# Transformer block with windowed and forget-gate attention, MLP and normalisations

A Trainium2 kernel in raw Bass, and a series of changes to it. Each change is traced through the code, then its result is given.

The kernel records operations for five queues (sp, pe, act, dve, pool) and then replays them, one queue per engine, with explicit semaphore marks as the only order between queues. Weights stream through a ring of 6 slots, RH and RL, as high and low parts, and each product is three matmuls accumulated in PSUM. One SBUF arena is cut by hand with `at`, so buffers of different phases share bytes and every reuse needs a mark. Windowed attention events are interleaved with the gate products, whose results go through GST to DRAM; the Forget events then run eight heads of four row blocks, u = 0 to 3, from a list sorted by planned time. UH and UL hold the normalised input until the S_vb products have read them, and `free_u` marks that point for the tiles laid over them.

## The inputs

The reference program's inputs, by name, type and shape:

~~~text
x: float32 [1, 1024, 1024]
p: float32 [1, 1, 1024, 256]
g_mix: float32 [1, 1024]
w_in: float32 [1, 1024, 4360]
b_forget: float32 [1, 8]
swa_sinks: float32 [1, 8]
w_br_swa: float32 [1, 512, 1024]
w_br_fox: float32 [1, 512, 1024]
w_mix_out: float32 [1, 1024, 1024]
g_mlp: float32 [1, 1024]
w_ff1: float32 [1, 1024, 4096]
w_ff2: float32 [1, 4096, 1024]
g_ple: float32 [1, 1024]
w_ple_gate: float32 [1, 1024, 1024]
w_ple_proj: float32 [1, 256, 1024]
g_final: float32 [1024]
norm_w_2: float32 [1, 1024]
pool_in_w_2: float32 [1, 1024, 2048]
pool_group_w_2: float32 [1, 4, 256, 256]
pool_group_b_2: float32 [1, 4, 256]
pool_scale_2: float32 [1, 1024]
pool_out_w_2: float32 [1, 1024, 1024]
gla_in_w_2: float32 [0, 1024, 3088]
gla_gk_w_2: float32 [0, 16, 512]
gla_gk_b_2: float32 [0, 512]
gla_head_norm_w_2: float32 [0, 256]
gla_out_w_2: float32 [0, 1024, 1024]
final_norm_w_2: float32 [1024]
~~~

## The kernel

This version passes the check below. Parts that the changes do not touch are left out, as marked.

~~~python
from contextlib import ExitStack
import numpy as np
import concourse.bass as bass
from concourse import mybir
F32 = mybir.dt.float32
F32R = mybir.dt.float32r
ALU = mybir.AluOpType
ACT = mybir.ActivationFunctionType
AX_X = mybir.AxisListType.X
P = 128
D = 1024
NT = 8
EPS = 1e-6
FAR = 1e38
class Queue:
    def __init__(self, sem):
        self.sem, self.count, self.ops, self.met = sem, 0, [], {}
    def wait(self, *marks):
        for m in marks:
            if m is None:
                continue
            if isinstance(m, list):
# ... lines 23 to 26 left out
    def do(self, fn, *marks, signal=True):
        self.wait(*marks)
        if not signal:
            self.ops.append((fn, None, 0))
            return None
        self.count += 1
        self.ops.append((fn, self.sem, 1))
        return (self.sem, self.count)
    def run(self, eng):
        for fn, sem, n in self.ops:
            if fn is None:
                eng.wait_ge(sem, n)
            elif sem is None:
                fn(eng)
            else:
                fn(eng).then_inc(sem, n)
class DmaSem:
    def __init__(self, sem):
        self.sem, self.count = sem, 0
def build(nc, A, out):
    ctx = ExitStack()
    with ctx:
        def new_sem(name):
            return ctx.enter_context(nc.semaphore(name))
        SIZE = 212832
        arena = ctx.enter_context(nc.sbuf_tensor("arena", [P, SIZE // 4], F32))
        ARENA0 = (16481 + 31) // 32 * 32
        def at(name, off, shape, dt=F32):
            n = int(np.prod(shape[1:])) * 4
            assert off + n <= SIZE, (name, off, n)
            return nc.alloc_sbuf_tensor_at(name, list(shape), dt, offset=ARENA0 + off)
        K = 1024
        NRING = 6
        RH = at("RH", 0, [P, NRING, 1024], F32R)
        RAW = at("RAW", 24 * K, [P, NRING, 1024])
        RL = at("RL", 24 * K, [P, NRING, 1024], F32R)
        o = 48 * K
        CST = at("CST", o, [P, 4, 128])
        o += 2048
        INV = at("INV", o, [P, 4, 16])
        o += 256
        SM = at("SM", o, [P, 256])
        o += 1024
        OGB = o
        GB = at("GB", o, [P, D])
        o += 4096
        OH = o
        H = at("H", OH, [P, NT, D])
        OU = OH + 32 * K
        UH = at("UH", OU, [P, NT, D], F32R)
        UL = at("UL", OU + 32 * K, [P, NT, D], F32R)
        OX = OU + 64 * K
        ident, causal, tri, ones = (CST[:, i, :] for i in range(4))
        PS = ctx.enter_context(nc.psum_tensor("PS", [P, 8, 512], F32))
# ... lines 81 to 86 left out
        def dsem(name):
            return DmaSem(new_sem(name))
        small_at = [0]
        def small(n):
            a = small_at[0]
            small_at[0] += n
            assert small_at[0] <= 256
            return SM[:, a:a + n]
# ... lines 95 to 110 left out
        gates_d = nc.dram_tensor("gates_scratch", [16, P, D], F32, kind="Internal").ap()
        h2_d = nc.dram_tensor("h2_scratch", [P, NT, D], F32, kind="Internal").ap()
        loads = []
        def load(parts, n):
            loads.append((parts, n))
            return len(loads) - 1
        def load_k2(w, r0, c0):
            src = w[r0:r0 + 256, c0:c0 + 512].rearrange("(k p) c -> p k c", p=P)
            return load([(lambda s: s.rearrange("p (k c) -> p k c", k=2), src)], 1024)
        def load_k4(w, r0, nk, c0):
            src = w[r0:r0 + nk * P, c0:c0 + 256].rearrange("(k p) c -> p k c", p=P)
            return load([(lambda s: s[:, 0:nk * 256].rearrange("p (k c) -> p k c", k=nk), src)], nk * 256)
        class Slab:
            def __init__(self, idx, per, width):
                self.idx, self.per, self.width = idx, per, width
                self.last = per * len(idx) - 1
            def load_of(self, k):
                return self.idx[k // self.per]
            def at(self, k, c0, c1):
                need(self.load_of(min(k + 2, self.last)))
                s = self.load_of(k) % NRING
                a = (k % self.per) * self.width
                return RH[:, s, a + c0:a + c1], RL[:, s, a + c0:a + c1]
        def slab512(w, r0, c0, nk=8):
            return Slab([load_k2(w, r0 + 256 * j, c0) for j in range(nk // 2)], 2, 512)
        def slab256(w, r0, c0, nk=8):
            step = min(nk, 4)
            return Slab([load_k4(w, r0 + P * step * j, step, c0) for j in range(nk // step)], step, 256)
# ... lines 139 to 182 left out
        def split_all_but(n):
            while len(to_split) > n:
                split(to_split.pop(0))
        def need(i):
            while to_split and to_split[0] <= i:
                split(to_split.pop(0))
        freed = [None] * 8
        turn, held = [0], []
        def banks(n):
            got = []
            while len(got) < n:
                if turn[0] not in held:
                    got.append(turn[0])
                turn[0] = (turn[0] + 1) % 8
            return got
        def products(groups, ks, order="kout", release=(), between=None):
            if order == "seq" and not release:
                split_all_but(0)
            last_use = {}
            steps = [(k, g) for k in ks for g in range(len(groups))] if order == "kout" else \
                [(k, g) for g in range(len(groups)) for k in ks]
            for n, (k, g) in enumerate(steps):
                last_use[k] = n
            ends = [None] * len(groups)
            of_load = {}
            for slab in release:
                for k in ks:
                    ld = slab.load_of(k)
                    of_load[ld] = max(of_load.get(ld, 0), last_use[k])
            for n, (k, g) in enumerate(steps):
                o_ap, b, operands = groups[g]
                (sh, sl), (mh, ml), marks = operands(k)
                first, last = k == ks[0], k == ks[-1]
                if first:
                    pe.wait(freed[b])
                pe.wait(marks)
                pe.do(lambda e, o_ap=o_ap, sh=sh, mh=mh, first=first: e.matmul(o_ap, sh, mh, start=first, stop=False),
                      signal=False)
                pe.do(lambda e, o_ap=o_ap, sh=sh, ml=ml: e.matmul(o_ap, sh, ml, start=False, stop=False), signal=False)
                out_of = [ld for ld, m in of_load.items() if m == n]
                mark = pe.do(lambda e, o_ap=o_ap, sl=sl, mh=mh, last=last:
                             e.matmul(o_ap, sl, mh, start=False, stop=last), signal=last or bool(out_of))
                if last:
                    ends[g] = mark
                for ld in sorted(out_of):
                    fetch(ld + NRING, mark)
                    if order == "kout":
                        split_all_but(2)
                if between and k in between and g == len(groups) - 1:
                    between[k]()
            return ends
        def bank(b, n=512):
            return PS[:, b, 0:n]
        u_ready = [None] * NT
        def by_columns(slab, j, half, b, hi=None, lo=None, ready=None, cols=(0, 512)):
            hi, lo, ready = hi or UH, lo or UL, ready or u_ready
            t0, t1 = 512 * half + cols[0], 512 * half + cols[1]
            def operands(k):
                r = ready(k, half) if callable(ready) else ready[t0 // P:t1 // P]
                return slab.at(k, 128 * j, 128 * j + 128), (hi[:, k, t0:t1], lo[:, k, t0:t1]), \
                    [split_done[slab.load_of(k)], r]
            return (PS[:, b, cols[0]:cols[1]], b, operands)
        def by_tokens(slab, t, b, c0=0, c1=512, hi=None, lo=None, ready=None, o_ap=None):
            hi, lo = hi or UH, lo or UL
            def operands(k):
                r = ready(k, t) if callable(ready) else (ready or u_ready)[t]
                return (hi[:, k, P * t:P * t + P], lo[:, k, P * t:P * t + P]), slab.at(k, c0, c1), \
                    [split_done[slab.load_of(k)], r]
            return (bank(b, c1 - c0) if o_ap is None else o_ap, b, operands)
        ssq, rms, rst, mhalf = small(NT), small(NT), small(NT), small(1)
        mhalf_done = pool.do(lambda e: e.memset(mhalf, -0.5))
        XS = [at(f"XT{i}", OX + 4096 * i, [P, D]) for i in range(NT)]
# ... lines 255 to 264 left out
        def scaled(t, dst, src, gain, *marks):
            return dve.do(lambda e: e.scalar_tensor_tensor(out=dst, in0=src, scalar=rst[:, t:t + 1], in1=gain,
                                                           op0=ALU.mult, op1=ALU.mult), summed[t], *marks)
        def norm(t, src, gain, *marks):
            xs_m[t] = scaled(t, XS[t % len(XS)][:, :], src, gain, xs_read[t % len(XS)], *marks)
# ... lines 270 to 308 left out
        def first_sum(t):
            sum_squares(t, H[:, t, :], None, x_in[t])
        def first_norm(t):
            norm(t, H[:, t, :], GB[:, :], gb_ready)
        def first(what, t):
            return lambda: (first_sum, first_norm, to_u)["snu".index(what)](t)
        def in_turn(text):
            for v in text.split():
                first(v[0], int(v[1]))()
# ... lines 318 to 320 left out
        VB = at("VB", OH, [P, 8, NT, P], F32R)
        KD = at("KD", OX, [P, 2, 2, D], F32R)
        VA = at("VA", OX + 16 * K, [P, NT, 2, P], F32R)
        QS = at("QS", OH, [P, 4, D], F32R)
        STG = [at(f"STG{i}", OX + 40 * K + 4096 * i, [P, 2, 512], F32R) for i in range(4)]
        GST = [at(f"GST{i}", OX + 32 * K + 2048 * i, [P, 512]) for i in range(2)]
        BIAS = at("BIAS", OX + 48 * K, [P, 8, 256])
        FT = at("FT", OX + 24 * K, [P, 6, 64])
        CT = at("CT", OX + 26 * K, [P, P])
        cn_d = nc.dram_tensor("cn_scratch", [64, P], F32, kind="Internal").ap()
        qa_d, qb_d, kb_d = (nc.dram_tensor(f"{n}_scratch", [4, 2, P, D], F32, kind="Internal").ap()
# ... lines 332 to 334 left out
        def spill(dst, scale, done):
# ... lines 336 to 345 left out
            return evac
        def first_half_first(slab, between, evac):
            for hf in range(2):
                bs = banks(4)
# ... lines 350 to 382 left out
        F = small(64)
# ... lines 384 to 422 left out
        C = small(64)
# ... lines 424 to 459 left out
        def stack(dst, src, j, r, ds, *marks):
            own = slice(64 * r, 64 * r + 64)
            dma(dst[0:64, :].bitcast(F32), src[j, 0, own, :], ds, *marks)
            return dma(dst[64:P, :].bitcast(F32), src[j, 1, own, :], ds, *marks)
        def out_of(done, j):
            return [done[j, 0], done[j, 1]]
        qs_ready = [None, None]
        def load_qs(g, *marks):
            for a in range(4):
                j = 2 * g + a // 2
                qs_ready[g] = stack(QS[:, a, :], qa_d, j, a % 2, q_ds[g], out_of(qa_out, j), *marks)
        load_qs(0, x_read)
        bias_ready = dma(BIAS[:, :, :], A["c_bias"], dsem("bias"), stg_out)
        T = [at(f"T{i}", OH + (16 + 4 * i) * K, [P, D]) for i in range(2)]
        PRH, PRL = (at(f"PR{n}", OH + (24 + 4 * i) * K, [P, 2, 512], F32R) for i, n in enumerate("HL"))
        OA = [at("OA0", OX + 24 * K, [P, 2, D]), at("OA1", OX + 40 * K, [P, 2, D])]
        TMP = [at(f"TMP{i}", OGB + 2048 * i, [P, 512]) for i in range(2)]
# ... lines 477 to 479 left out
        def transposes(b, blocks, *ready):
# ... lines 481 to 484 left out
            return m
        def high_part(b, dst, w, turned, *slot_free):
            return act.do(lambda e: e.activation(dst[:, 0:w], PS[:, b, 0:w], ACT.Copy), turned, *slot_free)
        def low_part(b, dst, hi, w, high):
            freed[b] = m = dve.do(lambda e: e.tensor_tensor(dst[:, 0:w], PS[:, b, 0:w], hi[:, 0:w].bitcast(F32),
                                                            ALU.subtract), high)
            return m
        class Sum:
            def __init__(self, b, even, odd, end):
                self.b, self.i, self.end = b, n_ev[0] % 2, end
                n_ev[0] += 1
                self.jobs = [j for j in ((slice(0, 64), slice(64, P), even), (slice(64, P), slice(0, 64), odd)) if j[2]]
            def act(self):
                b, i = self.b, self.i
                for own, other, (col, dst) in self.jobs:
                    self.copied = act.do(lambda e, own=own, other=other, col=col: e.activation(
                        col(TMP[i][own, :]), col(bank(b)[other, :]), ACT.Copy), self.end, tmp_read[i])
            def dve(self, *marks):
                b, i = self.b, self.i
                for own, other, (col, dst) in self.jobs:
                    d = dve.do(lambda e, own=own, col=col, dst=dst: e.tensor_tensor(
                        dst[own], col(bank(b)[own, :]), col(TMP[i][own, :]), ALU.add), self.copied, *marks)
                freed[b] = tmp_read[i] = d
        events = []
        def plan(when, fn, *args):
            events.append((when, len(events), fn, args))
        mx, nm, es, den = (F[:, 16 * i:16 * i + 16] for i in range(4))
        scored, windows = {}, []
        class Window:
# ... lines 514 to 533 left out
            def bias(self, r):
                i, g, w, tv, b = self.i, self.g, self.w, self.tv, 4 + r
                t_free = self.t_before.turned[self.t_before.last] if self.t_before else None
                for x in range(2):
                    a = 2 * r + x
                    c = 4 * (i % 4) + a
                    self.top = freed[b] = scored[i] = dve.do(lambda e, a=a, x=x, c=c: e.tensor_tensor_reduce(
                        tv[:, a, :], PS[:, b, 256 * x:256 * x + w], BIAS[:, 4 * g + a, 256 - w:256],
                        1.0, -FAR, ALU.add, ALU.max, mx[:, c:c + 1]), self.end, bias_ready, t_free, x_read,
                                                             c_done)
            def maximum(self):
                sk, q = snk[:, 4 * self.g:4 * self.g + 4], self.q
                m = dve.do(lambda e: e.tensor_tensor(mx[:, q], mx[:, q], sk, ALU.max), self.top, sc_ready)
                self.shift = pool.do(lambda e: e.tensor_scalar(nm[:, q], mx[:, q], -1.0, None, ALU.mult), m)
                self.sink = pool.do(lambda e: e.tensor_tensor(es[:, q], sk, mx[:, q], ALU.subtract), m)
            def probs(self, r):
                tv, q = self.tv, self.q
                if r == 0:
                    self.summed.append(act.do(lambda e: e.activation(es[:, q], es[:, q], ACT.Exp), self.sink))
                for a in (2 * r, 2 * r + 1):
                    c = 4 * (self.i % 4) + a
                    m = act.do(lambda e, a=a, c=c: e.activation(tv[:, a, :], tv[:, a, :], ACT.Exp, bias=nm[:, c:c + 1],
                                                                accum_out=den[:, c:c + 1]), self.shift)
                self.summed.append(m)
            def inverse(self):
                q = self.q
                d = dve.do(lambda e: e.tensor_tensor(den[:, q], den[:, q], es[:, q], ALU.add), self.summed)
                self.rden = dve.do(lambda e: e.reciprocal(den[:, q], den[:, q]), d)
            def norm(self):
                tv, q, w = self.tv, self.q, self.w
                self.normed = pool.do(lambda e: e.tensor_tensor(tv, tv, den[:, q].unsqueeze(2).to_broadcast([P, 4, w]),
                                                                ALU.mult), self.rden, self.summed)
            def turn(self, k):
                self.turned[k] = transposes(6, [self.tv[:, a, P * k:P * k + P] for a in range(4)], self.normed)
            def split_high(self, k):
                before = self.pr_before
                slot_free = before.valued[min(k, before.last)] if before else x_read
                self.high[k] = high_part(6, PRH[:, k, :], 512, self.turned[k], slot_free)
            def split_low(self, k):
                self.low[k] = low_part(6, PRL[:, k, :], PRH[:, k, :], 512, self.high[k])
            def values(self, k):
# ... lines 575 to 578 left out
                for part, pr in enumerate((PRH, PRL)):
                    m = pe.do(lambda e, pr=pr, part=part: e.matmul(
                        bank(b), VA[:, tile, g, :], pr[:, k, :], start=(k == 0 and part == 0),
                        stop=(k == last and part == 1)), signal=(part == 1))
                self.valued[k] = m
                if k == last:
                    dst = OA[g][:, :, P * self.n:P * self.n + P]
                    view = lambda r: (lambda v: v.rearrange("p (j r c) -> p j r c", j=2, r=2)[:, :, r, :])
                    self.sum = Sum(b, (view(0), dst), (view(1), dst), m)
            def schedule(self, at):
                for r in range(2):
                    plan(at, self.scores, r)
                    plan(at + 1, self.bias, r)
                    plan(at + 2 + r, self.probs, r)
                plan(at + 1, self.maximum)
                plan(at + 4, self.inverse)
                plan(at + 4, self.norm)
                for k in range(self.last + 1):
                    plan(at + 8.5 + 2.75 * k, self.turn, k)
                    plan(at + 8.5 + 2.75 * k, self.split_high, k)
                    plan(at + 8.5 + 2.75 * k, self.split_low, k)
                    plan(at + 10.5 + 2.5 * k, self.values, k)
                plan(at + 14.5, lambda: self.sum.act())
                plan(at + 14.5, lambda: self.sum.dve(oa_free[self.g]))
                if self.i == NT - 1:
                    plan(at + 2, lambda: load_qs(1, scored[self.i]))
        gst_ds = [dsem(f"gst{i}") for i in range(2)]
        gate_stored = {}
        stored = [None] * 2
        for g in range(2):
            for n in range(NT):
                Window(NT * g + n, g, n).schedule(10 + 6.75 * (NT * g + n) + 1.5 * g)
        events.sort(key=lambda v: v[:2])
        steps = [0]
        def due(until):
            while events and events[0][0] <= until:
                _, _, fn, args = events.pop(0)
                fn(*args)
        def step():
            due(steps[0])
            steps[0] += 1
        for s in range(4):
            for j in range(4):
                bs = [2 * (j % 2), 2 * (j % 2) + 1]
                ends = products([by_columns(S_gt[s], j, h, bs[h]) for h in range(2)], range(8), "kout",
                                release=[S_gt[s]] if j == 3 else (), between={k: step for k in range(8)})
                for h in range(2):
                    g = GST[h][:, :]
                    freed[bs[h]] = m = act.do(lambda e, g=g, b=bs[h]: e.activation(g, bank(b), ACT.Copy), ends[h], stored[h])
                    gate_stored[4 * s + j, h] = stored[h] = dma(gates_d[4 * s + j, :, 512 * h:512 * h + 512], g,
                                                                gst_ds[h], m)
        due(1000)
        window_end = [(pe.sem, pe.count), (dve.sem, dve.count)]
        QK = [(at(f"Q{n}", oq, [P, D], F32R), at(f"K{n}", ok, [P, 2, D], F32R)) for n, oq, ok in (
            ("E", OX + 32 * K, OU + 56 * K), ("O", OU, OU + 4 * K), ("F", OX + 4 * K, OX + 8 * K))]
        NC = [at(f"NC{n}", on, [P, D]) for n, on in (("E", OU + 36 * K), ("O", OX + 48 * K), ("F", OX + 52 * K))]
        BAND, EYE = at("BAND", OX + 36 * K, [P, 3 * P], F32R), at("EYE", OX + 38 * K, [P, P], F32R)
        for dst, src in ((EYE[:, :], ident), (BAND[:, P:2 * P], causal)):
            act.do(lambda e, dst=dst, src=src: e.activation(dst, src, ACT.Copy), c_ready)
        for k, v in ((0, 0.0), (2, -FAR)):
            band_done = act.do(lambda e, k=k, v=v: e.activation(BAND[:, P * k:P * k + P], causal, ACT.Copy,
                                                                 bias=v, scale=0.0), c_ready)
        nc_ds = [dsem(f"nc{i}") for i in range(3)]
        qk_ds = [dsem(f"qk{i}") for i in range(3)]
        nc_in, qk_ready = {}, {}
        nc_read, qk_read = [None, window_end, window_end], [[stored], None, window_end]
        cn_v = cn_d.rearrange("(t h) c -> h t c", h=8)
        def place(h):
            return h % 2 if h else 2
        def fox_load_qk(h):
            i, j, r = place(h), h // 2, h % 2
            own = slice(64 * r, 64 * r + 64)
            marks = out_of(qb_out, j) + out_of(kb_out, j) + [qk_read[i], free_u if h else None]
            q, k = QK[i]
            stack(q, qb_d, j, r, qk_ds[i], marks)
            for part in range(2):
                for half in (slice(0, 64), slice(64, P)):
                    qk_ready[h] = dma(k[half, part, :].bitcast(F32), kb_d[j, part, own, :], qk_ds[i], marks)
        def fox_load_c(h):
            i = place(h)
            nc_in[h] = dma(NC[i].rearrange("p (t c) -> p t c", t=NT), cn_v[h].partition_broadcast(P),
                           nc_ds[i], cn_out, nc_read[i], free_u if h else None)
        free_u = None
        fox_load_qk(0)
        fox_load_c(0)
        vb_done = {}
        for t0 in (0, 4):
            bs = banks(4)
            ends = products([by_tokens(S_vb, t0 + n, bs[n]) for n in range(4)], range(8), "kout",
                            release=[S_vb] if t0 else ())
            for n in range(4):
                t, b = t0 + n, bs[n]
                v = bank(b).rearrange("p (h c) -> p h c", h=8)
                m = act.do(lambda e, t=t, v=v: e.activation(VB[:, :, t, 0:64], v, ACT.Copy), ends[n], window_end)
                freed[b] = vb_done[t] = dve.do(lambda e, t=t, v=v: e.tensor_tensor(
                    VB[:, :, t, 64:P], v, VB[:, :, t, 0:64].bitcast(F32), ALU.subtract), m)
        free_u = (pe.sem, pe.count)
        fox_load_qk(1)
        fox_load_c(1)
        OT = OU + 16 * K
        PFH, PFL = (at(f"PF{n}", OU + 40 * K + 8 * K * i, [P, 4, 512], F32R) for i, n in enumerate("HL"))
        n_turns, forgets, pf_valued = [0], {}, {}
        OB = at("OB", OX, [P, 4, D])
        ob_free = [window_end, free_u]
        FTILE = {(3, 0): 0, (3, 1): 4, (2, 0): 16, (2, 1): 8, (1, 0): 12, (1, 1): 14, (0, 0): 11, (0, 1): 19}
        TF = {k: at(f"TF{k[0]}{k[1]}", OT + v * K, [P, 256 * (k[0] + 1)]) for k, v in FTILE.items()}
        TF[5, 0], TF[5, 1] = (at(f"TF5{i}", OX + (16 + 4 * i) * K, [P, D]) for i in range(2))
        TF[4, 0], TF[4, 1] = (at(f"TF4{i}", (OX + 52 * K, OU + 12 * K)[i], [P, 768]) for i in range(2))
        fmx, fnm, fden = (small(8) for _ in range(3))
        class Forget:
            def __init__(self, i, h, u):
                self.i, self.h, self.u = i, h, u
                self.n = 256 * (u + 1)
                self.nb = 1 if u < 2 else 2
                self.slot = u + 2 if u >= 2 and h % 2 else u
                self.tiles = [TF[self.slot, par][:, :] for par in range(2)]
                self.turns = list(range(n_turns[0], n_turns[0] + u + 1))
                n_turns[0] += u + 1
                self.turned, self.high, self.low = {}, {}, {}
                self.before = forgets.get((h - (2 if u >= 2 else 1), u))
                forgets[h, u] = self
                self.end, self.top, self.shift, self.summed, self.rden, self.normed = ([None, None] for _ in range(6))
            def cols(self, par):
                c = 2 * (self.i % 4)
                return slice(c + par, c + par + 1) if self.u == 3 else slice(c, c + 2)
            def scores(self, par):
                h, u, n, nb, x = self.h, self.u, self.n, self.nb, place(self.h)
                q, kk = QK[x]
                w = n // nb
                t, sb = 2 * u + par, 2 * par
                pe.wait(freed[sb], freed[sb + 1], qk_ready[h])
                for ch in range(nb):
                    for part in range(2):
                        pe.do(lambda e, ch=ch, part=part: e.matmul(
                            PS[:, sb + ch, 0:w], q[:, P * t:P * t + P], kk[:, part, w * ch:w * ch + w],
                            start=(part == 0), stop=(part == 1 and ch < nb - 1)), signal=False)
                self.end[par] = qk_read[x] = pe.do(lambda e: e.matmul(
                    PS[:, sb + nb - 1, w - 256:w], EYE[:, :], BAND[:, P - P * par:3 * P - P * par], start=False, stop=True),
                                                   band_done)
            def bias(self, par):
                u, n, nb, x, sb = self.u, self.n, self.nb, place(self.h), 2 * par
                c = 2 * (self.i % 4) + par
                s = PS[:, sb:sb + nb, 0:n // nb]
                tv = self.tiles[par].rearrange("p (b c) -> p b c", b=nb)
                kv = NC[x][:, 0:n].rearrange("p (b c) -> p b c", b=nb)
                if self.before:
                    t_free = self.before.turned[self.before.u]
                else:
                    t_free = [window_end, nc_read[2] if self.slot == 4 else None]
                self.top[par] = freed[sb] = freed[sb + 1] = nc_read[x] = dve.do(lambda e: e.tensor_tensor_reduce(
                    tv, s, kv, 1.0, -FAR, ALU.add, ALU.max, fmx[:, c:c + 1]), self.end[par], nc_in[self.h], t_free, free_u)
            def maximum(self, par):
                cc, t = self.cols(par), 2 * self.u
                cq = C3[:, t + par:t + par + 1, self.h] if self.u == 3 else C3[:, t:t + 2, self.h]
                m = pool.do(lambda e: e.tensor_tensor(fmx[:, cc], fmx[:, cc], cq, ALU.add), self.top, c_done)
                m = pool.do(lambda e: e.tensor_tensor(fnm[:, cc], cq, fmx[:, cc], ALU.subtract), m)
                self.shift = [m if x == par or self.u < 3 else self.shift[x] for x in range(2)]
            def probs(self, par):
                c, tv = 2 * (self.i % 4) + par, self.tiles[par]
                self.summed[par] = act.do(lambda e: e.activation(tv, tv, ACT.Exp, bias=fnm[:, c:c + 1],
                                                                 accum_out=fden[:, c:c + 1]), self.shift[par])
            def inverse(self, par):
                cc = self.cols(par)
                m = dve.do(lambda e: e.reciprocal(fden[:, cc], fden[:, cc]), self.summed)
                self.rden = [m if x == par or self.u < 3 else self.rden[x] for x in range(2)]
            def norm(self, par):
                c, tv, n = 2 * (self.i % 4) + par, self.tiles[par], self.n
                self.normed[par] = pool.do(lambda e: e.tensor_tensor(tv, tv, fden[:, c:c + 1].to_broadcast([P, n]),
                                                                     ALU.mult), self.rden[par], self.summed[par])
            def turn(self, k):
                self.turned[k] = transposes(
                    4 + self.turns[k] % 2,
                    [self.tiles[par][:, P * x:P * x + P] for x in (2 * k, 2 * k + 1) for par in range(2)], self.normed)
            def split_high(self, k):
                m = self.turns[k]
                self.high[k] = high_part(4 + m % 2, PFH[:, m % 4, :], 512, self.turned[k],
                                         pf_valued[m - 4] if m >= 4 else free_u)
            def split_low(self, k):
                m = self.turns[k]
                self.low[k] = low_part(4 + m % 2, PFL[:, m % 4, :], PFH[:, m % 4, :], 512, self.high[k])
            def values(self, k):
                h, u, b, slot = self.h, self.u, 6 + self.i % 2, self.turns[k] % 4
                if k == 0:
                    pe.wait(freed[b])
                last = 2 * u + 1
                for x in (2 * k, 2 * k + 1):
                    pe.wait(self.low[k], vb_done[x])
                    for part, pr in enumerate((PFH, PFL)):
                        m = pe.do(lambda e, x=x, pr=pr, part=part: e.matmul(
                            PS[:, b, 0:256], VB[:, h, x, :], pr[:, slot, 256 * (x % 2):256 * (x % 2) + 256],
                            start=(x == 0 and part == 0), stop=(x == last and part == 1)), signal=(part == 1))
                pf_valued[self.turns[k]] = m
                if k == u:
# ... lines 772 to 774 left out
            def schedule(self, at):
                u = self.u
                score = ((1.75, 2.75), (1, 2.25), (1.25, 2), (2.25, 4))[u]
                for par in range(2):
                    top = at + (score[par] if u == 3 else score[1]) + 1.5
                    plan(at + score[par], self.scores, par)
                    plan(at + score[par] + 1.5, self.bias, par)
                    if u == 3 or par:
                        plan(top, self.maximum, par)
                    late = par if u < 3 else 0
                    plan(top + 1.75 + late, self.probs, par)
                    if u == 3 or par:
                        plan(top + 2.5 + late, self.inverse, par)
                top = at + score[1] + 1.5
                for par in range(2):
                    plan(at + score[par] + 4 if u == 3 else top + 3.5 + 1.25 * par, self.norm, par)
                for k in range(u + 1):
                    plan(at + k + 10.75, self.turn, k)
                    plan(at + k + 11.75, self.split_high, k)
                    plan(at + k + 12.5, self.split_low, k)
                    plan(at + k + 14.75, self.values, k)
                plan(at + u + 15.75, lambda: self.sum.act())
                plan(at + u + 16.25, lambda: self.sum.dve(ob_free, qk_read[2], nc_read[2]))
                if u == 0:
                    plan(at + 17.5, split_out, self.h // 4, self.h % 4, 0)
                    plan(at + 19.5, split_out, self.h // 4, self.h % 4, 1)
                if u == 0 and self.h < 6:
                    plan(at + 3, fox_load_qk, self.h + 2)
                    plan(at + 4.5, fox_load_c, self.h + 2)
        OAH, OBH = (at(n, OH + 16 * K * i, [P, 4, D], F32R) for i, n in enumerate(("OAH", "OBH")))
        OBL = at("OBL", OX, [P, 4, D], F32R)
        OAL = [at("OAL0", OX + 24 * K, [P, 2, D], F32R), at("OAL1", OX + 40 * K, [P, 2, D], F32R)]
        low = {1: [OBL[:, j, :] for j in range(4)], 0: [OAL[j // 2][:, j % 2, :] for j in range(4)]}
        ot_ready, vb_read = {}, {}
        def split_out(br, j, half):
            d = slice(512 * half, 512 * half + 512)
            src = OB[:, j, d] if br else OA[j // 2][:, j % 2, d]
            hi, lo = (OBH if br else OAH)[:, j, d], low[br][j][:, d]
            summed_up = (dve.sem, dve.count)
            a = act.do(lambda e: e.activation(hi, src, ACT.Copy), summed_up, vb_read[4 + j if br else j])
            q = dve if br and j == 3 else pool
            ot_ready[br, j, half] = q.do(lambda e: e.tensor_tensor(lo, src, hi.bitcast(F32), ALU.subtract), a)
        for h in range(8):
            for u, past in ((3, 0), (2, 4), (1, 7), (0, 9)):
                Forget(4 * h + 3 - u, h, u).schedule(10 * h + past)
        events.sort(key=lambda v: v[:2])
        def of_branch(br, slab, j, hf, b):
            d = slice(512 * hf, 512 * hf + 512)
            def operands(k):
                return slab.at(k, P * j, P * j + P), ((OBH if br else OAH)[:, k, d], low[br][k][:, d]), \
                    [split_done[slab.load_of(k)], ot_ready[br, k, hf]]
            return (bank(b), b, operands)
        due(83.5)
        steps[0] = 83.5
        def step_last():
            steps[0] += 1.25
            due(steps[0])
        turn[0] = 0
        bs_first = banks(4)
        first_ends = [products([of_branch(0, S_y[0][1], 0, hf, bs_first[hf])], range(4), "kout",
                               between={k: step_last for k in range(4)})[0] for hf in range(2)]
        due(1000)
        pe_mark = (pe.sem, pe.count)
        attn_end = [(dve.sem, dve.count), (act.sem, act.count), (pool.sem, pool.count)]
        G = [at(f"G{i}", OX + 16 * K + 4096 * i, [P, 2, 512]) for i in range(2)]
        Y = [at(f"Y{i}", OX + 48 * K + 4096 * i, [P, 2, 512]) for i in range(2)]
        g_in_ds = [dsem("g_in0"), dsem("g_in1")]
        g_read, y_read = [attn_end + [pe_mark]] * 2, [attn_end + [pe_mark]] * 2
        mix_ready = {}
        def fetch_gates(i):
            if i >= 16:
                return None
# ... lines 847 to 853 left out
        def into_u(j, hf):
            y, d = Y[hf][:, 0, :], slice(512 * hf, 512 * hf + 512)
            m = act.do(lambda e: e.activation(UH[:, j, d], y, ACT.Copy), added[j, hf], pe_mark, attn_end)
            mix_ready[j, hf] = y_read[hf] = dve.do(lambda e: e.tensor_tensor(
                UL[:, j, d], y, UH[:, j, d].bitcast(F32), ALU.subtract), m, pe_mark)
        def gate_values(i):
            g = G[i % 2][:, :, :]
            g_in[i] = act.do(lambda e: e.activation(g, g, ACT.Sigmoid), g_in[i])
        for j in range(8):
            bs = banks(4) if j else bs_first
            sf, sa = S_y[j // 4]
            jj = j % 4
# ... lines 866 to 868 left out
            for br, slab in ((1, sf), (0, sa)) if j else ((1, sf),):
                ends[2 * br:2 * br + 2] = products([of_branch(br, slab, jj, hf, bs[2 * br + hf]) for hf in range(2)], range(4),
                                 "kout", release=[slab] if jj == 3 else ())
            for hf in range(2):
                gate_values(2 * j + hf)
            y_end = ends[1]
            for hf in range(2):
                i = 2 * j + hf
                q = i % 2
                ba, bb = bs[hf], bs[2 + hf]
                freed[ba] = m1 = dve.do(lambda e, q=q, ba=ba: e.tensor_tensor(Y[q][:, 0, :], bank(ba), G[q][:, 0, :], ALU.mult),
                                        ends[hf], g_in[i], y_read[q])
                freed[bb] = m2 = dve.do(lambda e, q=q, bb=bb: e.tensor_tensor(Y[q][:, 1, :], bank(bb), G[q][:, 1, :], ALU.mult),
                                        ends[2 + hf], g_in[i])
                g_read[q] = m2
# ... lines 884 to 891 left out
        def add_to_h(t, c, b, mark, *marks):
            d = slice(512 * c, 512 * c + 512)
            freed[b] = dve.do(lambda e: e.tensor_tensor(H[:, t, d], bank(b), H[:, t, d], ALU.add), mark, *marks)
            return freed[b]
        def into_h(slabs, operands_of, then):
            for c in range(2):
                for t0 in (0, 4):
                    bs = banks(4)
                    if c == 0:
                        ends = products([operands_of(slabs[c], t0 + n, bs[n]) for n in range(4)], range(8), "kout",
                                        release=[slabs[c]] if t0 else ())
                        for n in range(4):
                            h_done[t0 + n] = add_to_h(t0 + n, c, bs[n], ends[n], h_done[t0 + n])
                        continue
                    for n in range(4):
                        t = t0 + n
                        end, = products([operands_of(slabs[c], t, bs[n])], range(8), "seq",
                                        release=[slabs[c]] if t == NT - 1 else ())
                        h_done[t] = add_to_h(t, c, bs[n], end, h_done[t])
                        then(t, end)
        u_free = {}
        XS = [at(f"XS{i}", OX + 48 * K + 4096 * i, [P, D]) for i in range(2)]
        xs_read = list(y_read)
        SQ = at("SQ", OX + 12 * K, [P, D])
# ... lines 916 to 921 left out
        def norm_mlp(t, end):
            u_free[t] = end
            norm_step(t, GB[:, :], gb_ready)
        into_h(S_mx, lambda s, t, b: by_tokens(s, t, b, ready=lambda k, t: mix_ready[k, t // 4]), norm_mlp)
        def fifth_and(gain, ready):
            to_u(5, u_free[5])
            norm(7, H[:, 7, :], gain, ready)
        HH, HL = (at(f"HID{n}", OX + 16 * K * i, [P, 4, D], F32R) for i, n in enumerate("HL"))
        R = [at(f"R{i}", OX + 32 * K + 2048 * i, [P, 512]) for i in range(2)]
# ... lines 931 to 933 left out
        PST = at("PST", OX + 40 * K, [P, NT, 256])
        p_in = dma(PST[:, :, :], p_v, dsem("p_in"), y_end)
        def squared_relu(j, hf, b, end):
            i = n_r[0] % 2
            n_r[0] += 1
            d = slice(512 * hf, 512 * hf + 512)
            freed[b] = m = dve.do(lambda e: e.tensor_scalar(R[i][:, :], bank(b), 0.0, None, ALU.max), end, r_read[i],
                                  y_end)
            a = act.do(lambda e: e.activation(HH[:, j, d], R[i][:, :], ACT.Square), m, hid_free)
# ... lines 943 to 948 left out
        def norm_ple(t, end):
            u_free[t] = last_f1
            norm_step(t, GB[:, :], gbp_ready)
        PTH, PTL = (at(f"PLE{n}", OX + (32 + 8 * i) * K, [P, 2, D], F32R) for i, n in enumerate("HL"))
# ... lines 953 to 1001 left out
        SG = [at(f"SG{i}", OX + 2048 * i, [P, 512]) for i in range(4)]
# ... lines 1003 to 1015 left out
        def sum_h(t, mark):
            sum_squares(t, H[:, t, :], SQ[:, :], mark, sq_done[0])
            sq_done[0] = summed[t][1]
        def final_first(t):
            m = scaled(t, H[:, t, :], H[:, t, :], GB[:, :], gbf_ready)
            h2_stored[t] = dma(h2_d[:, t, :], H[:, t, :], h2_ds[t], m)
            sum_h(t, m)
        def final_second(t):
            norm(t, H[:, t, :], GB2[:, :], gb2_ready)
            h_read[t] = xs_m[t]
        def proj_of(c, t, b):
            return by_tokens(S_pp[c], t, b, hi=PTH, lo=PTL, ready=lambda k, t: pt_done[k, t // 4])
# ... lines 1028 to 1065 left out
        YH = [at(f"YH{i}", (OH, OX)[i], [P, 4, D], F32R) for i in range(2)]
        YL = [at(f"YL{i}", (OH, OX)[i] + 16 * K, [P, 4, D], F32R) for i in range(2)]
        YF = [at(f"YF{i}", (OH, OX)[i] + 16 * K, [P, 4, D]) for i in range(2)]
        PLH, PLL = (at(f"PL{n}", OX + 32 * K + 8 * K * i, [P, 2, D], F32R) for i, n in enumerate("HL"))
# ... lines 1070 to 1115 left out
        for g in range(4):
            su, sg, sw = S_pi[g]
            gr = [(j, hf) for j in range(2) for hf in range(2)]
            if g == 0:
# ... lines 1120 to 1122 left out
                def fifth():
                    to_u(5, u_free[5])
                    final_second(7)
                    h_free.append(h_read[7])
                def part(slab, bank_of, marks, which, between=None, release=(), cols=(0, 512)):
                    got = products([by_columns(slab, j, hf, bank_of[2 * j + hf], cols=cols) for j, hf in which], range(8), "kout",
                                   release=release, between=between)
# ... lines 1130 to 1159 left out
        RES = [at(f"RES{i}", OU + 32 * K + 4096 * i, [P, D]) for i in range(4)]
# ... lines 1161 to 1165 left out
        def last_sum(t):
            sum_squares(t, H2[:, t, :], RES[t % 4][:, :], h_done[t], out_done[t % 4])
        def last_norm(t):
            i = t % 4
            m = scaled(t, RES[i][:, :], H2[:, t, :], GB[:, :], gbo_ready)
            out_done[i] = dma(out_v[:, t, :], RES[i][:, :], out_ds[i], m)
# ... lines 1172 to 1176 left out
                    def __init__(self, slab, t, b):
                        self.slab, self.t, self.b = slab, t, b
# ... lines 1179 to 1202 left out
        def _(eng):
            sp.run(eng)
        @block.tensor
        def _(eng):
            pe.run(eng)
        @block.scalar
        def _(eng):
            act.run(eng)
        @block.vector
        def _(eng):
            dve.run(eng)
        @block.gpsimd
        def _(eng):
            pool.run(eng)
_INS = ["x", "p", "g_mix", "w_in", "b_forget", "swa_sinks", "w_br_swa", "w_br_fox", "w_mix_out", "g_mlp", "w_ff1",
# ... lines 1218 to 1235 left out
def kernel(**inputs):
# ... lines 1237 to 1247 left out
    for key, a in arrays.items():
        args[key[3:]] = nc.dram_tensor(key, a.shape, mybir.dt.from_np(a.dtype), kind="ExternalInput").ap()
    out = nc.dram_tensor("out_0", (1, 1024, D), F32, kind="ExternalOutput").ap()
# ... lines 1251 to 1254 left out
~~~

## The check

Each version is built for the chip and then run in the instruction-level simulator with its race detector on. The run must end, and the outputs must be finite and agree with the reference within bounds. A version can fail by a data race (a PSUM bank conflict among them), a semaphore race, a deadlock, NaN or inf, wrong values, a read of memory that it has not written, or a refusal by the build. The simulator fills memory that was never written with NaN and refuses most reads of bytes that still belong to an earlier tile.

## Change 1, to the kernel above

~~~diff
--- before.py
+++ after.py
@@ -648,7 +648,8 @@
         def fox_load_qk(h):
             i, j, r = place(h), h // 2, h % 2
             own = slice(64 * r, 64 * r + 64)
-            marks = out_of(qb_out, j) + out_of(kb_out, j) + [qk_read[i], free_u if h else None]
+            marks = out_of(qb_out, j) + out_of(kb_out, j) + [qk_read[i], free_u if h else None,
+                                                             forgets[0, 2].turned[2] if h == 2 else None]
             q, k = QK[i]
             stack(q, qb_d, j, r, qk_ds[i], marks)
             for part in range(2):
@@ -662,27 +663,15 @@
         fox_load_qk(0)
         fox_load_c(0)
         vb_done = {}
-        for t0 in (0, 4):
-            bs = banks(4)
-            ends = products([by_tokens(S_vb, t0 + n, bs[n]) for n in range(4)], range(8), "kout",
-                            release=[S_vb] if t0 else ())
-            for n in range(4):
-                t, b = t0 + n, bs[n]
-                v = bank(b).rearrange("p (h c) -> p h c", h=8)
-                m = act.do(lambda e, t=t, v=v: e.activation(VB[:, :, t, 0:64], v, ACT.Copy), ends[n], window_end)
-                freed[b] = vb_done[t] = dve.do(lambda e, t=t, v=v: e.tensor_tensor(
-                    VB[:, :, t, 64:P], v, VB[:, :, t, 0:64].bitcast(F32), ALU.subtract), m)
-        free_u = (pe.sem, pe.count)
-        fox_load_qk(1)
-        fox_load_c(1)
         OT = OU + 16 * K
         PFH, PFL = (at(f"PF{n}", OU + 40 * K + 8 * K * i, [P, 4, 512], F32R) for i, n in enumerate("HL"))
         n_turns, forgets, pf_valued = [0], {}, {}
         OB = at("OB", OX, [P, 4, D])
-        ob_free = [window_end, free_u]
+        ob_free = [window_end]
         FTILE = {(3, 0): 0, (3, 1): 4, (2, 0): 16, (2, 1): 8, (1, 0): 12, (1, 1): 14, (0, 0): 11, (0, 1): 19}
         TF = {k: at(f"TF{k[0]}{k[1]}", OT + v * K, [P, 256 * (k[0] + 1)]) for k, v in FTILE.items()}
         TF[5, 0], TF[5, 1] = (at(f"TF5{i}", OX + (16 + 4 * i) * K, [P, D]) for i in range(2))
+        TF[6, 0], TF[6, 1] = (at(f"TF6{i}", OX + (0, 32 * K)[i], [P, 768]) for i in range(2))
         TF[4, 0], TF[4, 1] = (at(f"TF4{i}", (OX + 52 * K, OU + 12 * K)[i], [P, 768]) for i in range(2))
         fmx, fnm, fden = (small(8) for _ in range(3))
         class Forget:
@@ -690,7 +679,7 @@
                 self.i, self.h, self.u = i, h, u
                 self.n = 256 * (u + 1)
                 self.nb = 1 if u < 2 else 2
-                self.slot = u + 2 if u >= 2 and h % 2 else u
+                self.slot = u + 2 if u == 3 and h % 2 == 0 or u == 2 and h % 2 else 6 if u == 2 and h == 0 else u
                 self.tiles = [TF[self.slot, par][:, :] for par in range(2)]
                 self.turns = list(range(n_turns[0], n_turns[0] + u + 1))
                 n_turns[0] += u + 1
@@ -796,10 +785,10 @@
                 plan(at + u + 15.75, lambda: self.sum.act())
                 plan(at + u + 16.25, lambda: self.sum.dve(ob_free, qk_read[2], nc_read[2]))
                 if u == 0:
-                    plan(at + 17.5, split_out, self.h // 4, self.h % 4, 0)
-                    plan(at + 19.5, split_out, self.h // 4, self.h % 4, 1)
+                    plan(at + 18, split_out, self.h // 4, self.h % 4, 0)
+                    plan(at + 24, split_out, self.h // 4, self.h % 4, 1)
                 if u == 0 and self.h < 6:
-                    plan(at + 3, fox_load_qk, self.h + 2)
+                    plan(at + (3 if self.h else 8), fox_load_qk, self.h + 2)
                     plan(at + 4.5, fox_load_c, self.h + 2)
         OAH, OBH = (at(n, OH + 16 * K * i, [P, 4, D], F32R) for i, n in enumerate(("OAH", "OBH")))
         OBL = at("OBL", OX, [P, 4, D], F32R)
@@ -816,16 +805,35 @@
             ot_ready[br, j, half] = q.do(lambda e: e.tensor_tensor(lo, src, hi.bitcast(F32), ALU.subtract), a)
         for h in range(8):
             for u, past in ((3, 0), (2, 4), (1, 7), (0, 9)):
-                Forget(4 * h + 3 - u, h, u).schedule(10 * h + past)
+                Forget(4 * h + 3 - u, h, u).schedule(10 * h + past + (2 if h else 0))
         events.sort(key=lambda v: v[:2])
+        def step_first():
+            steps[0] += 9 / 8
+            due(steps[0])
+        steps[0] = 0
+        turn[0] = 0
+        for t0 in (0, 4):
+            bs = banks(4)
+            ends = products([by_tokens(S_vb, t0 + n, bs[n]) for n in range(4)], range(8), "kout",
+                            release=[S_vb] if t0 else (), between={k: step_first for k in range(8)} if t0 else None)
+            for n in range(4):
+                t, b = t0 + n, bs[n]
+                v = bank(b).rearrange("p (h c) -> p h c", h=8)
+                m = act.do(lambda e, t=t, v=v: e.activation(VB[:, :, t, 0:64], v, ACT.Copy), ends[n], window_end)
+                freed[b] = vb_done[t] = dve.do(lambda e, t=t, v=v: e.tensor_tensor(
+                    VB[:, :, t, 64:P], v, VB[:, :, t, 0:64].bitcast(F32), ALU.subtract), m)
+        free_u = (pe.sem, pe.count)
+        ob_free.append(free_u)
+        fox_load_qk(1)
+        fox_load_c(1)
         def of_branch(br, slab, j, hf, b):
             d = slice(512 * hf, 512 * hf + 512)
             def operands(k):
                 return slab.at(k, P * j, P * j + P), ((OBH if br else OAH)[:, k, d], low[br][k][:, d]), \
                     [split_done[slab.load_of(k)], ot_ready[br, k, hf]]
             return (bank(b), b, operands)
-        due(83.5)
-        steps[0] = 83.5
+        due(85.5)
+        steps[0] = 85.5
         def step_last():
             steps[0] += 1.25
             due(steps[0])
~~~

The change moves the S_vb loop after the Forget scheduling, runs head 0's early events inside its second half through step_first, gives head 0 slots 5 and 6 with a new TF6 pair, and shifts several plan times. Two things are to be checked: whether bias writes TF[6, 1] only after the stores out of GST have completed, and whether head 0's writes before free_u is set avoid UH and UL.

In the last gate trip, s = 3 and j = 3, `gate_stored[4 * s + j, h] = stored[h] = dma(` issues the final stores out of GST, at OX + 32K to OX + 36K. `fox_load_c(0)` comes after that loop and goes through the same `dma` onto `sp`. Stores and load each have 128 partitions, so each uses all 16 DMA engines. The Trainium skill's DMA page states that a completion increment lands only after every earlier write from its engine. `bias` waits on `nc_in[self.h]`, all 16 increments, so both stores have landed before TF[6, 1] is written.

`step_first` adds 9/8 eight times and reaches 9. Up to 9, u = 3 runs from scores to norm (2.25 to 8), u = 2 runs scores, bias and maximum (5.25 to 7.5), and u = 1 runs one scores (8). Slot 5 is OX + 16K to OX + 24K; slot 6 is OX to OX + 3K and OX + 32K to OX + 35K. The rest goes to PSUM and SM. UH and UL end at OX, where OB starts, so none overlaps them. The first bias of u = 1, at 9.5, already carries `free_u`.

Verdict: it passes the check.

Result: the version passed the check.

## Change 2, on top of change 1

~~~diff
--- before.py
+++ after.py
@@ -679,7 +679,7 @@
                 self.i, self.h, self.u = i, h, u
                 self.n = 256 * (u + 1)
                 self.nb = 1 if u < 2 else 2
-                self.slot = u + 2 if u == 3 and h % 2 == 0 or u == 2 and h % 2 else 6 if u == 2 and h == 0 else u
+                self.slot = u + 2 if u >= 2 and h % 2 else u
                 self.tiles = [TF[self.slot, par][:, :] for par in range(2)]
                 self.turns = list(range(n_turns[0], n_turns[0] + u + 1))
                 n_turns[0] += u + 1
@@ -713,7 +713,7 @@
                 if self.before:
                     t_free = self.before.turned[self.before.u]
                 else:
-                    t_free = [window_end, nc_read[2] if self.slot == 4 else None]
+                    t_free = [window_end, stored if self.slot == 6 else None, nc_read[2] if self.slot == 4 else None]
                 self.top[par] = freed[sb] = freed[sb + 1] = nc_read[x] = dve.do(lambda e: e.tensor_tensor_reduce(
                     tv, s, kv, 1.0, -FAR, ALU.add, ALU.max, fmx[:, c:c + 1]), self.end[par], nc_in[self.h], t_free, free_u)
             def maximum(self, par):
~~~

The change returns Forget's slot choice to u + 2 for odd heads with u >= 2 and u otherwise, and adds stored to bias's wait for slot 6. Two things are to be checked: whether head 1's first writes to the TF5 tiles follow the last reads of VA, and whether head 0's bias writes to its TF tiles leave UH and UL intact until the S_vb products have read them.

Head 1's u = 3 takes slot 5, the TF5 tiles at OX + 16K to OX + 24K, exactly VA's 8K. VA is read by `Window.values` on PE. `window_end` takes `pe.count` after `due(1000)` has emitted every Window event, and head 1's `bias` has no `self.before`, so it waits on `window_end`. This place holds.

Head 0's u = 3 now takes slot 3. TF[3, 0] is at OU + 16K, 4K, which is UH[:, 4, :]. Its `bias` is planned at 3.75 and emitted by `step_first` after k = 3, when `steps[0]` is 4.5 and `free_u` is still None. It waits on scores, `nc_in[0]` and `window_end`. Pool's maximum follows, then `probs` rewrites the tile with Exp on ACT.

None of these waits for the k = 4 products, which read UH[:, 4, 512:1024] for tokens 4 to 7, and those products wait for none of them. The reads are unordered with the Exp write, a data race. TF[3, 1] over UH[:, 5, :] and TF[2, 1] over UH[:, 6, :] repeat the fault with biases at 5.5 and 7.5, for later k, so k = 4 is met first.

Verdict: it fails with a data race.

Result: the version failed with a data race.

~~~text
RaceCondition: Single-core race (core 0)
READ(UH_57) without proper synchronization with prior op WRITE(TF30_102) which is Activation instruction #283, but this READ is only synchronized with Activation instructions through #280.
Prior Instruction I-10992 : ACT Activation wait:S[done_pool]>=67 out=[dt.float32@TF30_102_set:[[1024, 128], [1, 1024]], dt.float32@SM_54_set+201:[[256, 128], [1, 1]]] in=[dt.float32@TF30_102_set:[[1024, 128], [1, 1024]], dt.float32@SM_54_set+193:[[256, 128], [1, 1]], 1, 0] func=ActivationFunctionType.Exp  update:S[done_act]++1
Current Instruction I-3190 :  PE Matmult out=[dt.float32@PS_set+2048:[[4096, 128], [1, 512]]] in=[dt.float32r@RH_49_set+3072:[[6144, 128], [1, 512]], dt.float32r@UH_57_set+4608:[[8192, 128], [1, 128]]] start_tensor_calc=False stop_tensor_calc=False tile_size=(128, 128) tile_position=(0, 0) 
~~~

## Change 3, on top of change 1

~~~diff
--- before.py
+++ after.py
@@ -713,7 +713,7 @@
                 if self.before:
                     t_free = self.before.turned[self.before.u]
                 else:
-                    t_free = [window_end, nc_read[2] if self.slot == 4 else None]
+                    t_free = [window_end, stored if self.slot == 6 else None, nc_read[2] if self.slot == 4 else None]
                 self.top[par] = freed[sb] = freed[sb + 1] = nc_read[x] = dve.do(lambda e: e.tensor_tensor_reduce(
                     tv, s, kv, 1.0, -FAR, ALU.add, ALU.max, fmx[:, c:c + 1]), self.end[par], nc_in[self.h], t_free, free_u)
             def maximum(self, par):
~~~

The change adds stored to the marks that bias waits on before the first write to a slot 6 tile. Two things are to be checked: whether stored, when bias is called, names the last DMA out of each GST buffer that TF[6, 1] overlaps, and whether fox_load_qk(2) overwrites TF[6, 1] only after the last transpose that reads it.

`stored` is a list of two entries, and each gate trip replaces `stored[h]` with the mark of the new store. With s and j from 0 to 3 there are 16 stores per buffer, each adding 16 to its own semaphore, so the final marks stand at 256. Head 0's u = 2 `bias` for par = 1 is planned at 7.5 and called inside the S_vb loop, after all the gate trips. TF[6, 1], OX + 32K to OX + 35K, overlaps GST[0] and half of GST[1], and DVE waits on both final marks before it writes.

Head 2's Q lies at OX + 32K, 4K, over TF[6, 1]. For u = 2 the turns are k = 0, 1, 2, planned at 14.75, 15.75 and 16.75, and k = 2 reads the last two blocks of each tile. `plan(at + (3 if self.h else 8), fox_load_qk, self.h + 2)` with at = 9 puts the load at 17, so `forgets[0, 2].turned[2]` exists when it is named. SP waits on that PE mark. The tensor engine page states that matmuls complete in program order, so all three turns have read the tile before Q lands.

Verdict: it passes the check.

Result: the version passed the check.
